# A change to a kernel

A Trainium2 kernel in raw Bass for eight cores. Each change is traced through the code before it is run; then its result is given, and at the end why.

## The inputs

From the reference program:

~~~python
D_MODEL = 1024
BATCH = 4
SEQ = 4096
DEPTH = 1
DEC_BATCH = 32
DEC_SEQ = 8
PAST_LEN = 8192
PAGE_SIZE = 128
N_DA_HEADS = 4
DA_DK = 64
DA_DV = 128
DA_WIDTH = N_DA_HEADS * DA_DV
QK_WIDTH = N_DA_HEADS * 2 * DA_DK
N_SG_GROUPS = 4
SG_CH = (D_MODEL - DA_WIDTH) // N_SG_GROUPS
SG_WIDTH = N_SG_GROUPS * SG_CH
CHUNK = 128
IN_WIDTH = 2 * QK_WIDTH + DA_WIDTH + 2 * SG_WIDTH
MIX_WIDTH = DA_WIDTH + SG_WIDTH
N_BUCKETS = 32
MAX_DISTANCE = 128
Q_BLOCK = 128
N_EXPERT_GROUPS = 4
EXPERTS_PER_GROUP = 4
N_EXPERTS = N_EXPERT_GROUPS * EXPERTS_PER_GROUP
TOP_K_IN_GROUP = 2
D_EXPERT = 512
N_MOD = 6
EPS = 1e-6
def setup_inputs(seed: int = 0) -> dict:
    key = jax.random.key(seed)
    ks = jax.random.split(key, 32)
    n_pages = PAST_LEN // PAGE_SIZE
    n_pool = (DEC_BATCH * n_pages * 5) // 4
    f32 = jnp.float32
    def nrm(k, shape, s):
        return jax.random.normal(k, shape, f32) * s
    page_table = jax.random.permutation(ks[6], n_pool)[:DEC_BATCH * n_pages]
    page_table = page_table.reshape(DEC_BATCH, n_pages).astype(jnp.int32)
    return {
        'x_prompt': nrm(ks[0], (BATCH, SEQ, D_MODEL), 1.0),
        'x_sample': nrm(ks[1], (DEC_BATCH, DEC_SEQ, D_MODEL), 1.0),
        'c_prompt': nrm(ks[2], (BATCH, D_MODEL), 1.0),
        'c_sample': nrm(ks[3], (DEC_BATCH, D_MODEL), 1.0),
        'cache_k': nrm(ks[4], (n_pool, DEPTH, PAGE_SIZE, N_DA_HEADS, 2 * DA_DK), 1.0),
        'cache_v': nrm(ks[5], (n_pool, DEPTH, PAGE_SIZE, N_DA_HEADS, DA_DV), 1.0),
        'page_table': page_table,
        'w_ada': nrm(ks[7], (DEPTH, D_MODEL, N_MOD * D_MODEL), 0.5 * D_MODEL ** -0.5),
        'b_ada': nrm(ks[8], (DEPTH, N_MOD * D_MODEL), 0.01),
        'w_in': nrm(ks[9], (DEPTH, D_MODEL, IN_WIDTH), D_MODEL ** -0.5),
        'w_o': nrm(ks[10], (DEPTH, MIX_WIDTH, D_MODEL), MIX_WIDTH ** -0.5),
        'lam_q1': nrm(ks[11], (DEPTH, DA_DK), 0.1),
        'lam_k1': nrm(ks[12], (DEPTH, DA_DK), 0.1),
        'lam_q2': nrm(ks[13], (DEPTH, DA_DK), 0.1),
        'lam_k2': nrm(ks[14], (DEPTH, DA_DK), 0.1),
        'g_subln': 1.0 + nrm(ks[15], (DEPTH, DA_DV), 0.02),
        'rel_bias': nrm(ks[16], (N_BUCKETS, N_DA_HEADS), 0.5),
        'g_sg_ln': 1.0 + nrm(ks[17], (DEPTH, N_SG_GROUPS, SG_CH), 0.02),
        'b_sg_ln': nrm(ks[18], (DEPTH, N_SG_GROUPS, SG_CH), 0.02),
        'w_s': nrm(ks[19], (DEPTH, N_SG_GROUPS, CHUNK, CHUNK), CHUNK ** -0.5),
        'b_s': 1.0 + nrm(ks[20], (DEPTH, N_SG_GROUPS, CHUNK), 0.1),
        'w_rg': nrm(ks[21], (DEPTH, D_MODEL, N_EXPERT_GROUPS), D_MODEL ** -0.5),
        'b_rg': nrm(ks[22], (DEPTH, N_EXPERT_GROUPS), 0.01),
        'w_re': nrm(ks[23], (DEPTH, D_MODEL, N_EXPERTS), D_MODEL ** -0.5),
        'b_re': nrm(ks[24], (DEPTH, N_EXPERTS), 0.01),
        'w_gate': nrm(ks[25], (DEPTH, N_EXPERTS, D_MODEL, D_EXPERT), D_MODEL ** -0.5),
        'w_up': nrm(ks[26], (DEPTH, N_EXPERTS, D_MODEL, D_EXPERT), D_MODEL ** -0.5),
        'w_down': nrm(ks[27], (DEPTH, N_EXPERTS, D_EXPERT, D_MODEL), D_EXPERT ** -0.5),
        'g_final': 1.0 + nrm(ks[28], (D_MODEL,), 0.02),
    }
~~~

## The kernel

This version passes the check below. Parts that the changes do not touch are left out, as marked.

~~~python
import numpy as np
import concourse.bass as bass
import concourse.mybir as mybir
F32 = mybir.dt.float32
BF16 = mybir.dt.bfloat16
I32 = mybir.dt.int32
AF = mybir.ActivationFunctionType
ALU = mybir.AluOpType
AX = mybir.AxisListType
_ESZ = {}
def _esz(dt):
    s = str(dt)
    if s not in _ESZ:
        if '32' in s:
            _ESZ[s] = 4
        elif '16' in s:
            _ESZ[s] = 2
        elif '64' in s:
            _ESZ[s] = 8
        else:
            _ESZ[s] = 1
    return _ESZ[s]
# ... lines 23 to 47 left out
    def __init__(self, id, eng, kind, fn):
        self.id = id
        self.eng = eng
        self.kind = kind
        self.fn = fn
        self.deps = {}
        self.marked = False
        self.rank = 0
        self.sem = None
        self.semval = 0
        self.waits = []
EPOCH = 2000
class Prog:
    def __init__(self, nc, n_dma_sems=40):
        self.nc = nc
        self.ops = []
        self.hist = {}
        self.n_dma_sems = n_dma_sems
        self.track_off = set()
    def _add(self, eng, kind, fn, reads, writes):
        op = Op(len(self.ops), eng, kind, fn)
        self.ops.append(op)
        for ap in reads:
            if ap is None or isinstance(ap, (int, float)):
                continue
            self._access(op, box(ap), False)
        for ap in writes:
            if ap is None:
                continue
            self._access(op, box(ap), True)
        return op
# ... lines 79 to 113 left out
    def mm(self, out, lhsT, rhs, start=True, stop=True, **kw):
        return self._add('pe', 'c', lambda e: e.matmul(out, lhsT, rhs, start=start, stop=stop, **kw),
                         [lhsT, rhs], [out])
    def tr(self, out, in_, ident):
        return self._add('pe', 'c', lambda e: e.transpose(out, in_, ident), [in_, ident], [out])
    def act(self, out, in_, func, bias=0.0, scale=1.0, accum_out=None):
        rd = [in_]
        if not isinstance(bias, (int, float)):
            rd.append(bias)
        if not isinstance(scale, (int, float)):
            rd.append(scale)
        kw = {}
        if accum_out is not None:
            kw['accum_out'] = accum_out
        return self._add('act', 'c', lambda e: e.activation(out, in_, func, bias=bias, scale=scale, **kw),
                         rd, [out, accum_out])
    def ts(self, eng, out, in0, s1, s2=None, op0=ALU.mult, op1=None, accum_out=None):
        rd = [in0]
        if not isinstance(s1, (int, float)):
            rd.append(s1)
        if s2 is not None and not isinstance(s2, (int, float)):
            rd.append(s2)
        kw = {}
        if op1 is not None:
            kw['op1'] = op1
        if accum_out is not None:
            kw['accum_out'] = accum_out
        return self._add(eng, 'c', lambda e: e.tensor_scalar(out, in0, s1, s2, op0, **kw), rd, [out, accum_out])
    def tt(self, eng, out, in0, in1, op):
        return self._add(eng, 'c', lambda e: e.tensor_tensor(out, in0, in1, op), [in0, in1], [out])
    def stt(self, eng, out, in0, scalar, in1, op0, op1):
        rd = [in0, in1]
        if not isinstance(scalar, (int, float)):
            rd.append(scalar)
        return self._add(eng, 'c', lambda e: e.scalar_tensor_tensor(out, in0, scalar, in1, op0, op1), rd, [out])
    def copy(self, eng, out, in_):
        if eng == 'act':
            return self._add('act', 'c', lambda e: e.copy(out, in_), [in_], [out])
        return self._add(eng, 'c', lambda e: e.tensor_copy(out, in_), [in_], [out])
    def red(self, eng, out, in_, op, axis=AX.X):
        return self._add(eng, 'c', lambda e: e.tensor_reduce(out, in_, axis, op), [in_], [out])
    def recip(self, out, in_):
        return self._add('dve', 'c', lambda e: e.reciprocal(out, in_), [in_], [out])
    def memset(self, eng, ap, val):
        return self._add(eng, 'c', lambda e: e.memset(ap, val), [], [ap])
    def dma(self, q, out, in_, extra_reads=(), **kw):
        kind = 'sw' if q == 'pool' else 'dma'
        return self._add(q, kind, lambda e: e.dma_start(out=out, in_=in_, **kw), [in_] + list(extra_reads), [out])
    def custom(self, eng, kind, fn, reads, writes):
        return self._add(eng, kind, fn, reads, writes)
    def emit(self):
# ... lines 165 to 183 left out
        def skip(p, op, typ):
            if p.kind != 'c':
                return False
            if p.eng == 'pe' and op.eng == 'pe' and op.kind == 'c':
                return True
            return False
# ... lines 190 to 225 left out
        with contextlib.ExitStack() as st:
            esem = {}
            for e in ['pe', 'act', 'dve', 'pool']:
                for k in range((cnt.get(e, 0) + EPOCH - 1) // EPOCH + 1):
                    esem[(e, k)] = st.enter_context(nc.semaphore('es_%s_%d' % (e, k)))
            dsem = [st.enter_context(nc.semaphore('ds_%d' % i)) for i in range(n_hw + n_sw)]
# ... lines 232 to 247 left out
            def _(eng):
                run('pe', eng)
            @block.scalar
            def _(eng):
                run('act', eng)
            @block.vector
            def _(eng):
                run('dve', eng)
            @block.gpsimd
            def _(eng):
                run('pool', eng)
            @block.sync
            def _(eng):
                run('sp', eng)
# ... lines 262 to 264 left out
D = 1024
EPS = 1e-6
LAM_INIT = 0.2
NCORES = 8
NEG = -30000.0
def _own_block(cpar, t):
    return 2 * t + ((t + cpar) % 2)
def _partner_block(cpar, t):
    return 2 * t + 1 - ((t + cpar) % 2)
def _pblk(t, pos):
    return (t // 2) * 4 + (t % 2) + 2 * pos
NT = 48
TPS = 12
def build_program(do_sample=True):
    nc = bass.Bass("TRN2", target_bir_lowering=False)
    def din(name, shape, dt=F32):
        return nc.dram_tensor(name, list(shape), dt, kind="ExternalInput").ap()
    def dout(name, shape, dt=F32):
        return nc.dram_tensor(name, list(shape), dt, kind="ExternalOutput").ap()
    xp = din("xp", [4096, D])
    xs = din("xs", [32, D])
    cin = din("cin", [5, D])
    w_ada = din("w_ada", [D, 6 * D])
    b_ada = din("b_ada", [1, 6 * D])
    w_in = din("w_in", [D, 2560])
# ... lines 290 to 332 left out
    x1scr = nc.dram_tensor("x1scr", [2176, D], F32, kind="Internal").ap()
    h2scr = nc.dram_tensor("h2scr", [2080, D], BF16, kind="Internal").ap()
    modscr = nc.dram_tensor("modscr", [5, 2 * D], F32, kind="Internal").ap()
    wbscr = nc.dram_tensor("wbscr", [2048, 12288], BF16, kind="Internal").ap()
    yscr = nc.dram_tensor("yscr", [NT * 128, D], F32, kind="Internal").ap()
    P = Prog(nc)
    with contextlib.ExitStack() as st:
      if True:
            def sb(name, shape, dt):
                return st.enter_context(nc.sbuf_tensor("s_" + name, list(shape), dt))
            A1 = sb("A1", [128, 52480], BF16)
            A2 = sb("A2", [128, 20480], BF16)
            idb = sb("idb", [128, 128], BF16)
            idf = sb("idf", [128, 128], F32)
# ... lines 347 to 352 left out
            EB = sb("EB", [128, 5, 4, 128], BF16)
# ... lines 354 to 356 left out
            wrt = sb("wrt", [128, 8, 20], F32)
            brB = sb("brB", [128, 20], F32)
            sml = sb("sml", [128, 64], F32)
            ssb = sb("ssb", [128, 64], F32)
            xt = [sb("xt%d" % i, [128, D], F32) for i in range(2)]
            sq = sb("sq", [128, D], BF16)
            cst = sb("cst", [128, 8], F32)
            xn = [sb("xn%d" % i, [128, D], BF16) for i in range(4)]
            W3 = sb("W3", [128, 13312], BF16)
            QT = A1[:, 0:8192].rearrange("p (h t) -> p h t", h=4)
            SGT = A1[:, 8192:16384].rearrange("p (g t) -> p g t", g=4)
            KT = A1[:, 16384:32768].rearrange("p (h t) -> p h t", h=4)
            VS = A1[:, 32768:49408].rearrange("p (b h c) -> p b h c", b=32, h=4)
            TAIL = A1[:, 49408:52480].bitcast(F32)
            VH = [A1[:, 41088 + i * 2048:41088 + (i + 1) * 2048].bitcast(F32) for i in range(4)]
            SH2 = [VH[2], VH[3]] + [A1[:, 16384 + i * 4096:16384 + i * 4096 + 2048].bitcast(F32) for i in range(2)]
            xbf = [VH[0], VH[1]] + [A2[:, 8192 + i * 2048:8192 + (i + 1) * 2048].bitcast(F32) for i in range(2)]
            h2T4 = A1[:, 32768:40960].bitcast(F32).rearrange("p (k t) -> p k t", k=8)
            h2b = [A1[:, 24576 + i * 1024:24576 + (i + 1) * 1024] for i in range(2)]
            lgT = A1[:, 28672:29696].bitcast(F32)
            WST = [A1[:, i * 12288:(i + 1) * 12288] for i in range(4)]
            WIN = A2[:, 0:20480].rearrange("p (k n) -> p k n", k=8)
            WO = KT[:, :, 2048:4096].rearrange("p h (k n) -> p h k n", k=2)
            RTALL = A2[:, 16384:16384 + 2048].bitcast(F32)
            LG = RTALL[:, 0:340].rearrange("p (b n) -> p b n", b=17)
            RW = A2[:, 8192:16384].bitcast(F32)
            hTs = [W3[:, i * 4096:(i + 1) * 4096].rearrange("p (k t) -> p k t", k=8) for i in range(2)]
            stg = [W3[:, 8192 + i * 1024:8192 + (i + 1) * 1024].bitcast(F32) for i in range(3)]
            k16s = [W3[:, 11264 + i * 512:11264 + (i + 1) * 512] for i in range(2)]
            vlbs = [W3[:, 12288 + i * 512:12288 + (i + 1) * 512] for i in range(2)]
            sgc = TAIL[:, 0:512]
            sqv = TAIL[:, 512:1024]
# ... lines 389 to 394 left out
            su0 = A1[:, 0:5120].bitcast(F32)
            su1 = A1[:, 5120:6400].bitcast(F32)
            su2 = A1[:, 6400:6656].bitcast(F32)
            su3 = A1[:, 8192:10240].bitcast(F32)
            su4 = A1[:, 10240:12288].bitcast(F32)
            PT = [W3[:, i * 1024:(i + 1) * 1024].rearrange("p (m q) -> p m q", m=4) for i in range(4)]
            gt_b = [W3[:, 4096 + i * 2048:4096 + (i + 1) * 2048].rearrange("p (r d) -> p r d", r=4) for i in range(2)]
            o4 = [W3[:, 8192 + i * 1024:8192 + (i + 1) * 1024].bitcast(F32).rearrange("p (h c) -> p h c", h=4) for i in range(4)]
            epe = [W3[:, 12288 + i * 32:12288 + (i + 1) * 32].bitcast(F32) for i in range(4)]
            ept = W3[:, 12416:12672].bitcast(F32)
            epq = gtmp
            aoT = [W3[:, 10240 + i * 512:10240 + (i + 1) * 512].rearrange("p (h t) -> p h t", h=4) for i in range(2)]
            x1b = [W3[:, i * 2048:(i + 1) * 2048].bitcast(F32) for i in range(2)]
            xnf = [W3[:, 4096 + i * 2048:4096 + (i + 1) * 2048].bitcast(F32) for i in range(3)]
            tmpf = W3[:, 11264:13312].bitcast(F32)
            xg = [W3[:, i * 1024:(i + 1) * 1024] for i in range(3)]
            xT = [W3[:, 3072 + i * 1024:3072 + (i + 1) * 1024].rearrange("p (k t) -> p k t", k=8) for i in range(2)]
            hrow = [W3[:, 5120 + i * 512:5120 + (i + 1) * 512] for i in range(2)]
            hTt = [W3[:, 6144 + i * 512:6144 + (i + 1) * 512].rearrange("p (f t) -> p f t", f=4) for i in range(2)]
            silt = [W3[:, 7168 + i * 1024:7168 + (i + 1) * 1024].bitcast(F32) for i in range(2)]
            yst = [W3[:, 9216 + i * 2048:9216 + (i + 1) * 2048].bitcast(F32) for i in range(2)]
            pall = st.enter_context(nc.psum_tensor("pb", [128, 4096], F32))
            pb = [pall[:, i * 512:(i + 1) * 512] for i in range(8)]
            pbi = [0]
            nbanks = [8]
            def nextbank():
                b = pb[pbi[0] % nbanks[0]]
                pbi[0] += 1
                return b
            ssi = [0]
            def sscols(n=4):
                i = ssi[0] % 16
                ssi[0] += 1
                return ssb[:, i * 4:(i * 4 + n)]
            evi = [0]
            def evac_eng():
                evi[0] += 1
                return 'dve' if evi[0] % 2 else 'act'
            def affine(eng, out, in_, s_ap, b_ap):
                if eng == 'act':
                    P.act(out, in_, AF.Identity, bias=b_ap, scale=s_ap)
                else:
                    P.ts(eng, out, in_, s_ap, b_ap, op0=ALU.mult, op1=ALU.add)
            def pcopy(eng, out, in_):
                if eng == 'act':
                    P.act(out, in_, AF.Copy)
                else:
                    P.copy(eng, out, in_)
# ... lines 443 to 446 left out
            SMB = sb("SMB", [32, 512], BF16)
            cint = xt[0][0:5, :]
            P.dma('sp', cint, cin)
            P.dma('sp', idf[:], identf_in)
            P.dma('sp', idb[:], ident_in)
            P.dma('sp', selsb[:], sel_in)
            P.memset('dve', onesb[:], 1.0)
            P.memset('dve', cst[:, 0:1], -0.5)
            def ada_load(n):
                wa = wach[n] if n < 3 else wach[3 + n % 2]
                P.dma('pool', wa, w_ada[:, n * 512:(n + 1) * 512].rearrange("(k p) n -> p k n", p=128))
            for n in range(4):
                ada_load(n)
            for k in range(8):
                P.dma('pool', WIN[:, k, :], w_in[k * 128:(k + 1) * 128, :])
            ada_load(4)
            scs = xt[1][0:5, :]
            P.act(scs, cint, AF.Silu)
            b0 = nextbank()
            for kc in range(8):
                P.tr(b0[:, kc * 5:(kc + 1) * 5], scs[:, kc * 128:(kc + 1) * 128], idf[0:5, 0:5])
            scT = cT[:].rearrange("p (k r) -> p k r", k=8)
            P.copy('dve', scT, b0[:, 0:40].rearrange("p (k r) -> p k r", k=8))
            def ada(n):
                wa = wach[n] if n < 3 else wach[3 + n % 2]
                P.dma('sp', bac[0:5, :], b_ada[:, n * 512:(n + 1) * 512].to_broadcast([5, 512]))
                bk = nextbank()
                for kc in range(8):
                    P.mm(bk[0:5, :], scT[:, kc, :], wa[:, kc, :], start=(kc == 0), stop=(kc == 7))
                P.tt('dve', mrow[0:5, :], bk[0:5, :], bac[0:5, :], ALU.add)
                if n >= 4 and n + 2 < 12:
                    ada_load(n + 2)
                part, c0 = n // 2, (n % 2) * 512
                if part < 2:
                    bk2 = nextbank()
                    for j in range(4):
                        P.tr(bk2[:, j * 5:(j + 1) * 5], mrow[0:5, j * 128:(j + 1) * 128], idf[0:5, 0:5])
                    P.ts('dve', modT[:, n * 4:(n + 1) * 4, :], bk2[:, 0:20].rearrange("p (k r) -> p k r", k=4),
                         1.0 * part, None, op0=ALU.add)
                elif part in (3, 4):
                    if part == 4:
                        P.ts('dve', mrow[0:5, :], mrow[0:5, :], 1.0, None, op0=ALU.add)
                    P.dma('sp', modscr[:, (n - 6) * 512:(n - 5) * 512], mrow[0:5, :])
                else:
                    Gp, Gs = (G1p, G1s) if part == 2 else (G2p, G2s)
                    bk3 = nextbank()
                    P.mm(bk3[:], selsb[0:5, 0:128], mrow[0:5, :])
                    P.copy('dve', Gp[:, c0:c0 + 512], bk3[:])
                    bk4 = nextbank()
                    P.mm(bk4[0:32, :], selsb[0:5, 128:160], mrow[0:5, :])
                    P.copy('dve', Gs[:, c0:c0 + 512], bk4[0:32, :])
            def xload(i):
                P.dma('sp', xt[i % 2][:], xp[i * 128:(i + 1) * 128, :])
            P.dma('sp', su0, biasg)
            P.dma('sp', su1, maskg)
            P.dma('sp', sml[:, 12:16], b31_in.to_broadcast([128, 4]))
# ... lines 503 to 509 left out
            P.dma('sp', bsSB[:], bsS_in.to_broadcast([128, 128]))
            P.dma('sp', brB[:], br_in.to_broadcast([128, 20]))
            P.dma('sp', wrt[:], wr_in.rearrange("(k p) n -> p k n", p=128))
            P.dma('sp', gT[:, 0:4], gsgT_in)
# ... lines 514 to 539 left out
            def norm_rows(x_ap, rows, out_ap, junk):
                s = sscols(4)
                P.act(junk, x_ap, AF.Square, accum_out=s[0:rows, 0:1])
                P.act(s[0:rows, 1:2], s[0:rows, 0:1], AF.Sqrt, bias=EPS, scale=1.0 / D)
                P.recip(s[0:rows, 2:3], s[0:rows, 1:2])
                P.ts('dve', out_ap, x_ap, s[0:rows, 2:3], None, op0=ALU.mult)
# ... lines 546 to 565 left out
            ppi = [0]
            def prepass(n, after=None):
                for _ in range(n):
                    e = ppi[0]
                    if e == 64:
                        return
                    ppi[0] += 1
                    P.dma('pool', wbscr[e * 32:(e + 1) * 32, :].rearrange("p (a b) -> p a b", a=6),
                          w_exp[e * 32:(e + 1) * 32, :].rearrange("p (a b) -> p a b", a=6),
                          extra_reads=[] if after is None else [after])
            def norms(src, t0, col):
                v = nsq[:].rearrange("p (h t) -> p h t", h=4)
                P.tt('dve', v, src[:, :, t0:t0 + 128], src[:, :, t0:t0 + 128], ALU.mult)
                for h in range(4):
                    P.mm(bNorm[:, col + h:col + h + 1], v[:, h, :], onesb[:, 0:1])
            def norm_blk(g, j):
                if g < 8:
                    i = g * 4 + j
                    norm_rows(xt[i % 2][:], 128, xn[j][:], xn[j][:])
                    if i + 2 < 32:
                        xload(i + 2)
                    elif i == 30:
                        P.dma('sp', xt[0][0:32, :], xs)
                elif j == 0:
                    norm_rows(xt[0][0:32, :], 32, xn[0][0:32, :], xn[0][0:32, :])
# ... lines 591 to 612 left out
            def stage_out(dst, bank):
                t_ = stg[sti[0] % 3]
                sti[0] += 1
                P.act(t_, bank[:], AF.Copy)
                P.dma('sp', dst, t_)
            def rows_mm(bank, hT, c0, j):
                for dk in range(8):
                    P.mm(bank[:], hT[:, dk, j * 128:(j + 1) * 128], WIN[:, dk, c0:c0 + 512], start=(dk == 0), stop=(dk == 7))
            def cols_mm(bank, hT, c0, t0):
                for h2 in range(2):
                    for dk in range(8):
                        P.mm(bank[:, h2 * 256:(h2 + 1) * 256], WIN[:, dk, c0 + h2 * 128:c0 + (h2 + 1) * 128], hT[:, dk, t0:t0 + 256],
                             start=(dk == 0), stop=(dk == 7))
            for n in range(4):
                ada(n)
            ada_load(5)
            xload(0)
            xload(1)
            for j in range(4):
                norm_blk(0, j)
            for dkp in range(4):
# ... lines 634 to 710 left out
            SK = sb("SK", [128, 4, 32], BF16)
            SVs = [xn[1 + s_ // 2][0:8, (s_ % 2) * 512:(s_ % 2 + 1) * 512] for s_ in range(4)]
            SQ = sb("SQ", [128, 4, 32], BF16)
            SGS = sb("SGS", [128, 4, 32], BF16)
# ... lines 715 to 784 left out
            def s_stage(j):
                c, h, u, sp_list = units[j]
                col0 = max(u - 2 * c, 0) * 128
                ps_ = pall[:, (j % 2) * 1024:(j % 2 + 1) * 1024].rearrange("p (m q) -> p m q", m=4)
                pt_ = PT[j % 4]
                for pos in range(2):
                    pblk = _pblk(u, pos)
                    for m in range(2):
                        P.mm(ps_[:, m * 2 + pos, col0:256], KT[m * 64:(m + 1) * 64, h, pblk * 128:(pblk + 1) * 128],
                             QT[m * 64:(m + 1) * 64, h, c * 256 + col0:(c + 1) * 256])
                P.act(pt_[:, :, col0:256], ps_[:, :, col0:256], AF.Exp, bias=negC, scale=0.125)
            def bias_stage(j):
                c, h, u, sp_list = units[j]
                pt_ = PT[j % 4]
                for (pos, a, idx) in sp_list:
                    pv = pt_[:, :, a:a + 128].rearrange("p (m s) q -> p m s q", m=2)[:, :, pos, :]
                    P.tt('dve', pv, pv,
                         EB[:, idx, h:h + 1, :].to_broadcast([128, 2, 128]), ALU.mult)
# ... lines 803 to 818 left out
            def scale_out(item):
                out, o_, r = item
                P.tt('dve', out, o_, r.rearrange("p (h a) -> p h a", a=1).to_broadcast([128, 4, 128]), ALU.mult)
# ... lines 822 to 840 left out
            SAO = sb("SAO", [128, 4, 32], BF16)
            def sample_steps():
# ... lines 843 to 845 left out
                SBT = xn[0][:, 0:512].bitcast(F32).rearrange("p (r c) -> p r c", r=4)
                SBN = xn[0][:, 512:768].bitcast(F32)
# ... lines 848 to 850 left out
                QB = xn[3][:, 0:256].rearrange("p (s h c) -> p s h c", s=4, h=4)
                blkm = SMB[0:32, :]
                tmp = [xt[0][:, i * 512:(i + 1) * 512] for i in range(2)]
                MXP = xt[1][:, 0:512].rearrange("p (t c) -> p t c", c=64)
# ... lines 855 to 882 left out
                def gather(n):
                    if n >= len(groups):
                        return
                    table, col = groups[n]
                    dst = gt_f[n % 3]
                    off = bass.IndirectOffsetOnAxis(ap=idx[:, col:col + 1], axis=0)
                    P.custom('pool', 'sw',
                             lambda e: e.indirect_dma_start(out=dst, out_offset=None, in_=table, in_offset=off),
                             [idx[:, col:col + 1]], [dst])
                def cast(n):
                    if n >= len(groups):
                        return
                    P.copy('dve', gt_b[n % 2], gt_f[n % 3].rearrange("p (r d) -> p r d", r=4))
                    gather(n + 3)
# ... lines 897 to 901 left out
                for s_ in range(4):
# ... lines 903 to 941 left out
                    def probs(ch):
                        Sc = S_all[:, ch * 8:(ch + 1) * 8, :]
                        t_ = tmp[ch % 2].rearrange("p (t c) -> p t c", c=64)
                        P.tt('dve', t_, Sc, MB.rearrange("p (a c) -> p a c", a=1).to_broadcast([128, 8, 64]), ALU.subtract)
                        P.act(A2[:, ch * 1024:ch * 1024 + 512], tmp[ch % 2], AF.Exp)
# ... lines 947 to 977 left out
                    yield 0.5
                    P.ts('dve', osb[0:32, :], oc[0:32, :], sm2[0:32, 5:6], None, op0=ALU.mult)
                    yield 0.3
                    P.tr(bK[:, 0:32], osb[0:32, :], idf[0:32, 0:32])
                    P.ts('dve', SAO[:, :, s_ * 8:(s_ + 1) * 8], bK[:, 0:32].rearrange("p (h q) -> p h q", h=4), gsubc, None, op0=ALU.mult)
                    yield 0.3
            if do_sample:
# ... lines 985 to 987 left out
                P.memset('dve', SAO[:], 0.0)
                steps = iter(())
            jlate = 2 + max(j for j, un in enumerate(units) if un[0] == 4)
            def b2_load(t):
                if t < 16:
                    prow = _pblk(t, 0) * 128
                    P.dma('sp', xbf[t % 4], xp[prow:prow + 128, :])
                elif t == 16:
                    P.dma('sp', xbf[0][0:32, :], xs)
            STEPS_TOTAL = 4 * (33 + 1.2 + 27.2 + 1.6)
            uw = [1.0 if u < 2 * c + 1 else 0.6 for (c, h, u, sp) in units]
            usum, done = 0.0, 0.0
# ... lines 1000 to 1033 left out
            iotab = xn[2][:, 128:256]
            P.dma('sp', rc, rconst_in)
            P.dma('sp', lstr, lstr_in)
            P.dma('sp', iotab, iotab_in)
            P.memset('dve', LG[:, 16, :], 0.0)
            def b2_rows(t):
                bk = nextbank()
                bv = bk[:].bitcast(BF16)
                for h in range(4):
                    P.tr(bv[:, h * 128:(h + 1) * 128], QT[:, h, t * 128:(t + 1) * 128], idb[:])
                P.ts('dve', aoT[t % 2], bv[:, 0:512].rearrange("p (h t) -> p h t", h=4), gsubc, None, op0=ALU.mult)
            def b2_out(t):
                if t < 16:
                    rows, Gt, sh, sc = 128, G1p, SH2[0], SH2[1]
                    chunks = [aoT[t % 2][:, h, :] for h in range(4)] + [SGT[:, g, t * 128:(t + 1) * 128] for g in range(4)]
                else:
                    rows, Gt, sh, sc = 32, G1s, SH2[2], SH2[3]
                    chunks = [SAO[:, h, :] for h in range(4)] + [SGS[:, g, :] for g in range(4)]
                R = slice(0, rows)
                for half in range(2):
                    C = slice(half * 512, (half + 1) * 512)
                    bk = nextbank()
                    for fc in range(8):
                        P.mm(bk[R, :], chunks[fc], WO[:, fc // 2, fc % 2, C], start=(fc == 0), stop=(fc == 7))
                    P.tt('dve', tmpf[R, C], bk[R, :], Gt[R, C], ALU.mult)
                x1, xn_ = x1b[t % 2][R, :], xnf[t % 3][R, :]
                P.tt('dve', x1, tmpf[R, :], xbf[t % 4][R, :], ALU.add)
                b2_load(t + 4)
                P.dma('sp', x1scr[t * 128:t * 128 + rows, :], x1)
                s = sscols(4)
                P.act(sq[R, :], x1, AF.Square, accum_out=s[R, 0:1])
                P.act(s[R, 1:2], s[R, 0:1], AF.Sqrt, bias=EPS, scale=1.0 / D)
                def rest():
                    P.recip(s[R, 2:3], s[R, 1:2])
                    P.stt('dve', xn_, x1, s[R, 2:3], sc[R, :], ALU.mult, ALU.mult)
                    P.tt('dve', xn_, xn_, sh[R, :], ALU.add)
                    hb = h2b[t % 2]
                    P.copy('act', hb[R, :], xn_)
                    P.dma('sp', h2scr[t * 128:t * 128 + rows, :], hb[R, :])
                return rest
            def b2_turn(t):
                rows = 128 if t < 16 else 32
                o = (t % 4) * 128
                for hf in range(2):
                    bk = nextbank()
                    for d4 in range(4):
                        dk = hf * 4 + d4
                        P.tr(bk[:, d4 * 128:d4 * 128 + rows], xnf[t % 3][0:rows, dk * 128:(dk + 1) * 128], idf[0:rows, 0:rows])
                    pcopy('act', h2T4[:, hf * 4:(hf + 1) * 4, o:o + rows],
                          bk[:].rearrange("p (k t) -> p k t", k=4)[:, :, 0:rows])
            def b2_logits(t):
                if t < 16:
                    bk = nextbank()
                    for dk in range(8):
                        P.mm(bk[0:20, :], wrt[:, dk, :], h2T4[:, dk, :], start=(dk == 0), stop=(dk == 7))
                    P.copy('dve', lgT[0:20, :], bk[0:20, :])
                    return
                bk = nextbank()
                for dk in range(8):
                    P.mm(bk[0:32, 0:20], h2T4[:, dk, 0:32], wrt[:, dk, :], start=(dk == 0), stop=(dk == 7))
                P.tt('dve', LG[0:32, 16, :], bk[0:32, 0:20], brB[0:32, :], ALU.add)
            def b2_lgturn(t):
                bk = nextbank()
                for j in range(4):
                    P.tr(bk[:, j * 20:(j + 1) * 20], lgT[0:20, j * 128:(j + 1) * 128], idf[0:20, 0:20])
                P.tt('dve', LG[:, t - 3:t + 1, :], bk[:, 0:80].rearrange("p (b n) -> p b n", b=4),
                     brB[:].rearrange("p (a n) -> p a n", a=1).to_broadcast([128, 4, 20]), ALU.add)
            b2_rows(0)
            rest = None
            for i in range(21):
                if i + 1 < 16:
                    b2_rows(i + 1)
                if rest:
                    rest()
                    rest = None
                if i < 17:
                    rest = b2_out(i)
                if i >= 3 and (i - 3) % 4 == 3 and i - 3 < 16:
                    b2_logits(i - 3)
                if 0 <= i - 2 < 17:
                    b2_turn(i - 2)
                if i >= 4 and (i - 4) % 4 == 3 and i - 4 < 16:
                    b2_lgturn(i - 4)
                if i - 2 == 16:
                    b2_logits(16)
                if i >= 7:
                    prepass(1, LG[:, (i - 7) // 4 * 4, :])
            RB = A2[:, 0:8192]
            HL = A1[:, 49152:49152 + 34 * 2 * NT].rearrange("p (i k t) -> p i k t", k=2, t=NT)
            routed = router(P, LG, RW, RB, HL, rc, lstr, iotab, onesb, nextbank)
            w1, w2, slots, tok, widx = routed
            gfinF = A2[:, 16384:18432].bitcast(F32)
            P.dma('sp', gfinF, gfin_in.to_broadcast([128, D]))
            x1r = [A2[:, i * 2048:(i + 1) * 2048].bitcast(F32) for i in range(4)]
            def x1_load(blk):
                if blk < 17:
                    rows = 128 if blk < 16 else 32
                    P.dma('sp', x1r[blk % 4][0:rows, :], x1scr[blk * 128:blk * 128 + rows, :])
            for blk in range(4):
                x1_load(blk)
            def gather(dst, table, col, skip):
                kw = dict(bounds_check=2047, oob_is_err=False) if skip else {}
                P.custom('pool', 'sw',
                         lambda e: e.indirect_dma_start(out=dst, out_offset=None, in_=table,
                                                        in_offset=bass.IndirectOffsetOnAxis(ap=col, axis=0), **kw),
                         [col, table], [dst])
            order = [(i % 4) * TPS + i // 4 for i in range(NT)]
            banks = dict(G=[pb[0], pb[1]], U=[pb[2], pb[3]], X=[pb[4]], H=[pb[5]], Y=[pb[6], pb[7]])
            def load_x(i):
                gather(xg[i % 3], h2scr, tok[:, order[i]:order[i] + 1], False)
            def load_w(i):
                gather(WST[i % 4], wbscr, widx[:, order[i]:order[i] + 1], True)
            def x_turn(i):
                bv = banks['X'][0][:].bitcast(BF16)
                for dk in range(8):
                    P.tr(bv[:, dk * 128:(dk + 1) * 128], xg[i % 3][:, dk * 128:(dk + 1) * 128], idb[:])
                P.copy('dve', xT[i % 2], bv.rearrange("p (k t) -> p k t", k=8))
            def half(i, bank, off):
                W = WST[i % 4]
                for dk in range(8):
                    P.mm(bank[:], xT[i % 2][:, dk, :], W[:, off + dk * 512:off + (dk + 1) * 512],
                         start=(dk == 0), stop=(dk == 7))
            def gate(i):
                half(i, banks['G'][i % 2], 0)
            def up(i):
                bg, bu = banks['G'][i % 2], banks['U'][i % 2]
                P.act(silt[i % 2], bg[:], AF.Silu)
                half(i, bu, 4096)
                P.tt('dve', hrow[i % 2], silt[i % 2], bu[:], ALU.mult)
            def h_turn(i):
                bv = banks['H'][0][:].bitcast(BF16)
                for fc in range(4):
                    P.tr(bv[:, fc * 128:(fc + 1) * 128], hrow[i % 2][:, fc * 128:(fc + 1) * 128], idb[:])
                P.act(hTt[i % 2], bv[:, 0:512].rearrange("p (f t) -> p f t", f=4), AF.Copy)
            def down(i):
                W = WST[i % 4]
# ... lines 1170 to 1205 left out
            FB = [[A1[:, (j * 4 + k) * 2048:(j * 4 + k + 1) * 2048].bitcast(F32) for k in range(4)] for j in range(4)]
            stats = {}
            def fin_load(blk):
                if blk < 17:
                    rows = 128 if blk < 16 else 32
                    for k in range(2):
                        gather(FB[blk % 4][k][0:rows, :], yscr, slots[0:rows, k * 17 + blk:k * 17 + blk + 1], False)
# ... lines 1213 to 1225 left out
            def fin_out(blk):
                rows = 128 if blk < 16 else 32
                t_, o_ = [a_[0:rows, :] for a_ in FB[blk % 4][2:4]]
                s = stats.pop(blk)
                P.recip(s[0:rows, 2:3], s[0:rows, 1:2])
                P.stt('dve', o_, t_, s[0:rows, 2:3], gfinF[0:rows, :], ALU.mult, ALU.mult)
                P.dma('sp', yp[blk * 128:(blk + 1) * 128, :] if blk < 16 else ys, o_)
# ... lines 1233 to 1242 left out
def router(P, LG, RW, RB, hl, rc, lstr, iotab, onesb, nextbank):
    B = 17
    at = [0]
    def buf(n):
        a = RW[:, at[0]:at[0] + n]
        at[0] += n
        return a
# ... lines 1250 to 1254 left out
    sthr = rc[:, 80:129].rearrange("p (a t) -> p a t", a=1)
    bidx = rc[:, 160:194].rearrange("p (i a) -> p i a", a=1)
    lt16 = rc[:, 256:512].rearrange("p (e f) -> p e f", e=16)
    def b4(ap):
        return ap.to_broadcast([128, B, 4])
    lg = LG[:, :, 0:4]
    le = LG[:, :, 4:20].rearrange("p b (g j) -> p b g j", g=4)
    def tri(n, k):
        return buf(n * k).rearrange("p (b j) -> p b j", j=k)
    gmax, gm2, gsum, m1, m2, dd = [tri(B, 1) for _ in range(6)]
    gsel, t4, sel, mask1, mask2 = [tri(B, 4) for _ in range(5)]
    def first_max(out, src, mx, tmp):
        P.red('dve', mx[:, :, 0], src, ALU.max)
        P.tt('dve', out, src, b4(mx), ALU.is_equal)
        P.tt('dve', tmp, out, prio.to_broadcast([128, B, 4]), ALU.mult)
        P.red('dve', gm2[:, :, 0], tmp, ALU.max)
        P.tt('dve', out, tmp, b4(gm2), ALU.is_equal)
# ... lines 1272 to 1295 left out
    M = RB[:, 0:272].rearrange("p (b e) -> p b e", e=16)
# ... lines 1297 to 1299 left out
    P.mm(Rv, lstr, M, start=True, stop=False)
# ... lines 1301 to 1320 left out
    slot = buf(34)
# ... lines 1322 to 1325 left out
    sloti = buf(34).bitcast(I32)
    P.copy('dve', sloti, slot)
    cmpw = RB[:, 512:512 + 1536].bitcast(F32).rearrange("p (t e) -> p t e", e=16)
    P.tt('dve', cmpw, tid.to_broadcast([128, NT, 16]), tend.rearrange("p (a e) -> p a e", a=1).to_broadcast([128, NT, 16]), ALU.is_ge)
    ev = buf(NT)
    P.red('dve', ev, cmpw, ALU.add)
    P.ts('dve', ev, ev, 15.0, None, op0=ALU.min)
    same = buf(NT)
    ev4 = ev.rearrange("p (s t) -> p s t", s=4)
    same4 = same.rearrange("p (s t) -> p s t", s=4)
    P.memset('dve', same, 0.0)
    P.tt('dve', same4[:, :, 1:TPS], ev4[:, :, 1:TPS], ev4[:, :, 0:TPS - 1], ALU.is_equal)
    P.ts('dve', ev, ev, 128.0, pcol, op0=ALU.mult, op1=ALU.add)
    widx = buf(NT).bitcast(I32)
    P.stt('dve', widx, same, 4096.0, ev, ALU.mult, ALU.add)
    ge = RB[:, 512:512 + 3332].bitcast(F32).rearrange("p (i t) -> p i t", t=NT + 1)
    slot3 = slot.rearrange("p (i a) -> p i a", a=1)
    P.tt('dve', ge, slot3.to_broadcast([128, 34, NT + 1]), sthr.to_broadcast([128, 34, NT + 1]), ALU.is_ge)
    tix = buf(34)
    P.red('dve', tix, ge[:, :, 1:NT + 1], ALU.add)
    oht = RB[:, 3904:3904 + 1632].rearrange("p (i t) -> p i t", t=NT)
    P.tt('dve', oht, ge[:, :, 0:NT], ge[:, :, 1:NT + 1], ALU.subtract)
    P.stt('dve', slot, tix, -128.0, slot, ALU.mult, ALU.add)
    P.tt('dve', hl[:, :, 0, :], oht, bidx.to_broadcast([128, 34, NT]), ALU.mult)
    P.ts('dve', hl[:, :, 1, :], oht, pcol, None, op0=ALU.mult)
    bL = nextbank()
    Lv = bL[:, 0:2 * NT]
    ohp = [RB[:, 5632 + i * 128:5632 + (i + 1) * 128] for i in range(16)]
    for i in range(34):
        o = ohp[i % 16]
        P.ts('dve', o, iotab, slot[:, i:i + 1], None, op0=ALU.is_equal)
        P.mm(Lv, o, hl[:, i, :, :], start=(i == 0), stop=(i == 33))
    lo = buf(NT)
    P.copy('dve', lo, bL[:, NT:2 * NT])
    tok = buf(NT).bitcast(I32)
    P.stt('dve', tok, bL[:, 0:NT], 128.0, lo, ALU.mult, ALU.add)
    return w1, w2, sloti, tok, widx
def sample_attention(P, nc, L):
    raise NotImplementedError
def _t5_bucket_np(n):
    n = np.maximum(n, 0)
    nf = np.maximum(n, 1).astype(np.float32)
    large = 16 + (np.log(nf / 16) / np.log(128 / 16) * 16).astype(np.int32)
    large = np.minimum(large, 31)
    return np.where(n < 16, n, large)
_CACHE = {}
DO_SAMPLE = True
def kernel(x_prompt, x_sample, c_prompt, c_sample, cache_k, cache_v, page_table,
# ... lines 1374 to 1376 left out
    A = lambda a: np.ascontiguousarray(np.asarray(a))
# ... lines 1378 to 1382 left out
    nc, P = _CACHE[key]
# ... lines 1384 to 1414 left out
    def rows(w):
        e, k, n = w.shape
        return w.reshape(e, k // 128, 128, n).transpose(0, 2, 1, 3).reshape(e * 128, -1)
# ... lines 1418 to 1432 left out
        w_ada=A(w_ada)[0], b_ada=A(b_ada), w_in=A(w_in)[0], w_o=A(w_o)[0], lam4=lam4,
# ... lines 1434 to 1483 left out
        m.update(xp=xpc, xs=np.ascontiguousarray(x_sample[4 * c:4 * c + 4].reshape(32, D)), cin=cinc, biasg=bg, maskg=mg)
# ... lines 1485 to 1490 left out
    R = list(res.results) + [res.results[0]] * (NCORES - ncr)
# ... lines 1492 to 1512 left out
~~~

## The check

Each version is built for the chip and then run in the instruction-level simulator with its race detector on. The run must end, and the outputs must be finite and agree with the reference within bounds. A version can fail by a data race, a semaphore race, a deadlock, NaN or inf, wrong values, a read of memory that it has not written, or a refusal by the build. The simulator fills memory that was never written with NaN and refuses most reads of bytes that still belong to an earlier tile. The race detector takes semaphore waits and drains, with what follows from them, as order. Queue order serves between TensorE's matmuls and transposes, except in the row-tile case below; on another engine it does not order a compute instruction's write after an earlier compute instruction's read, whatever the distance. It also counts as data races, when nothing orders them, two engines on one PSUM bank and 32-partition quadrant, reads included; two matmuls from different row tiles of one tiling mode into one bank and quadrant; and two Pool instructions in which different Q7 cores both read or both write the same 16 partitions, the cores being counted from each operand's start partition. A wait on an engine's compute instruction covers its earlier compute instructions. Most reads of SBUF or PSUM bytes last written under another tensor's name are refused, padding included.

## Change 1, to the kernel above

~~~diff
--- before.py
+++ after.py
@@ -370,9 +370,10 @@
             TAIL = A1[:, 49408:52480].bitcast(F32)
             VH = [A1[:, 41088 + i * 2048:41088 + (i + 1) * 2048].bitcast(F32) for i in range(4)]
             SH2 = [VH[2], VH[3]] + [A1[:, 16384 + i * 4096:16384 + i * 4096 + 2048].bitcast(F32) for i in range(2)]
-            xbf = [VH[0], VH[1]] + [A2[:, 8192 + i * 2048:8192 + (i + 1) * 2048].bitcast(F32) for i in range(2)]
+            xbf = [VH[0], VH[1]] + [A2[:, i * 2048:(i + 1) * 2048].bitcast(F32) for i in range(2)]
             h2T4 = A1[:, 32768:40960].bitcast(F32).rearrange("p (k t) -> p k t", k=8)
             h2b = [A1[:, 24576 + i * 1024:24576 + (i + 1) * 1024] for i in range(2)]
+            h2b += [A2[:, 12288 + i * 1024:12288 + (i + 1) * 1024] for i in range(2)]
             lgT = A1[:, 28672:29696].bitcast(F32)
             WST = [A1[:, i * 12288:(i + 1) * 12288] for i in range(4)]
             WIN = A2[:, 0:20480].rearrange("p (k n) -> p k n", k=8)
@@ -405,6 +406,7 @@
             epq = gtmp
             aoT = [W3[:, 10240 + i * 512:10240 + (i + 1) * 512].rearrange("p (h t) -> p h t", h=4) for i in range(2)]
             x1b = [W3[:, i * 2048:(i + 1) * 2048].bitcast(F32) for i in range(2)]
+            x1b += [A2[:, 4096 + i * 2048:4096 + (i + 1) * 2048].bitcast(F32) for i in range(2)]
             xnf = [W3[:, 4096 + i * 2048:4096 + (i + 1) * 2048].bitcast(F32) for i in range(3)]
             tmpf = W3[:, 11264:13312].bitcast(F32)
             xg = [W3[:, i * 1024:(i + 1) * 1024] for i in range(3)]
@@ -455,11 +457,26 @@
             def ada_load(n):
                 wa = wach[n] if n < 3 else wach[3 + n % 2]
                 P.dma('pool', wa, w_ada[:, n * 512:(n + 1) * 512].rearrange("(k p) n -> p k n", p=128))
-            for n in range(4):
-                ada_load(n)
-            for k in range(8):
-                P.dma('pool', WIN[:, k, :], w_in[k * 128:(k + 1) * 128, :])
-            ada_load(4)
+            af = [A1[:, 32768 + i * 8192:32768 + (i + 1) * 8192].bitcast(F32) for i in range(2)]
+            wf = [W3[:, i * 5120:(i + 1) * 5120].bitcast(F32) for i in range(2)]
+            def ada_f32(n):
+                P.dma('sp', af[n % 2].rearrange("p (k n) -> p k n", k=8),
+                      w_ada[:, n * 512:(n + 1) * 512].rearrange("(k p) n -> p k n", p=128))
+            def ada_cast(n):
+                for hf in range(2):
+                    pcopy('act' if hf else 'dve', wach[n % 3][:, hf * 4:hf * 4 + 4, :],
+                          af[n % 2][:, hf * 2048:(hf + 1) * 2048].rearrange("p (k n) -> p k n", k=4))
+            def win_f32(k):
+                P.dma('sp', wf[k % 2], w_in[k * 128:(k + 1) * 128, :])
+            def win_cast(k):
+                for a_, b_, en in ((0, 1664, 'dve'), (1664, 2560, 'act')):
+                    pcopy(en, WIN[:, k, a_:b_], wf[k % 2][:, a_:b_])
+            ada_f32(0)
+            ada_f32(1)
+            win_f32(0)
+            win_f32(1)
+            def xload(i):
+                P.dma('sp', xt[i % 2][:], xp[i * 128:(i + 1) * 128, :])
             scs = xt[1][0:5, :]
             P.act(scs, cint, AF.Silu)
             b0 = nextbank()
@@ -468,7 +485,7 @@
             scT = cT[:].rearrange("p (k r) -> p k r", k=8)
             P.copy('dve', scT, b0[:, 0:40].rearrange("p (k r) -> p k r", k=8))
             def ada(n):
-                wa = wach[n] if n < 3 else wach[3 + n % 2]
+                wa = wach[n % 3] if n < 4 else wach[3 + n % 2]
                 P.dma('sp', bac[0:5, :], b_ada[:, n * 512:(n + 1) * 512].to_broadcast([5, 512]))
                 bk = nextbank()
                 for kc in range(8):
@@ -495,8 +512,20 @@
                     bk4 = nextbank()
                     P.mm(bk4[0:32, :], selsb[0:5, 128:160], mrow[0:5, :])
                     P.copy('dve', Gs[:, c0:c0 + 512], bk4[0:32, :])
-            def xload(i):
-                P.dma('sp', xt[i % 2][:], xp[i * 128:(i + 1) * 128, :])
+            for n in range(4):
+                ada_cast(n)
+                if n < 2:
+                    ada_f32(n + 2)
+                ada(n)
+                for k in (2 * n, 2 * n + 1):
+                    win_cast(k)
+                    if k + 2 < 8:
+                        win_f32(k + 2)
+                if n == 1:
+                    xload(0)
+                    xload(1)
+            ada_load(4)
+            ada_load(5)
             P.dma('sp', su0, biasg)
             P.dma('sp', su1, maskg)
             P.dma('sp', sml[:, 12:16], b31_in.to_broadcast([128, 4]))
@@ -623,11 +652,6 @@
                     for dk in range(8):
                         P.mm(bank[:, h2 * 256:(h2 + 1) * 256], WIN[:, dk, c0 + h2 * 128:c0 + (h2 + 1) * 128], hT[:, dk, t0:t0 + 256],
                              start=(dk == 0), stop=(dk == 7))
-            for n in range(4):
-                ada(n)
-            ada_load(5)
-            xload(0)
-            xload(1)
             for j in range(4):
                 norm_blk(0, j)
             for dkp in range(4):
@@ -988,12 +1012,15 @@
                 P.memset('dve', SAO[:], 0.0)
                 steps = iter(())
             jlate = 2 + max(j for j, un in enumerate(units) if un[0] == 4)
-            def b2_load(t):
-                if t < 16:
-                    prow = _pblk(t, 0) * 128
-                    P.dma('sp', xbf[t % 4], xp[prow:prow + 128, :])
-                elif t == 16:
-                    P.dma('sp', xbf[0][0:32, :], xs)
+            seq = [0, 1, 16] + list(range(2, 16))
+            def b2_load(p):
+                if p < 17:
+                    t = seq[p]
+                    if t < 16:
+                        prow = _pblk(t, 0) * 128
+                        P.dma('sp', xbf[p % 4], xp[prow:prow + 128, :])
+                    else:
+                        P.dma('sp', xbf[p % 4][0:32, :], xs)
             STEPS_TOTAL = 4 * (33 + 1.2 + 27.2 + 1.6)
             uw = [1.0 if u < 2 * c + 1 else 0.6 for (c, h, u, sp) in units]
             usum, done = 0.0, 0.0
@@ -1042,7 +1069,8 @@
                 for h in range(4):
                     P.tr(bv[:, h * 128:(h + 1) * 128], QT[:, h, t * 128:(t + 1) * 128], idb[:])
                 P.ts('dve', aoT[t % 2], bv[:, 0:512].rearrange("p (h t) -> p h t", h=4), gsubc, None, op0=ALU.mult)
-            def b2_out(t):
+            def b2_out(p):
+                t = seq[p]
                 if t < 16:
                     rows, Gt, sh, sc = 128, G1p, SH2[0], SH2[1]
                     chunks = [aoT[t % 2][:, h, :] for h in range(4)] + [SGT[:, g, t * 128:(t + 1) * 128] for g in range(4)]
@@ -1056,9 +1084,9 @@
                     for fc in range(8):
                         P.mm(bk[R, :], chunks[fc], WO[:, fc // 2, fc % 2, C], start=(fc == 0), stop=(fc == 7))
                     P.tt('dve', tmpf[R, C], bk[R, :], Gt[R, C], ALU.mult)
-                x1, xn_ = x1b[t % 2][R, :], xnf[t % 3][R, :]
-                P.tt('dve', x1, tmpf[R, :], xbf[t % 4][R, :], ALU.add)
-                b2_load(t + 4)
+                x1, xn_ = x1b[p % 4][R, :], xnf[p % 3][R, :]
+                P.tt('dve', x1, tmpf[R, :], xbf[p % 4][R, :], ALU.add)
+                b2_load(p + 4)
                 P.dma('sp', x1scr[t * 128:t * 128 + rows, :], x1)
                 s = sscols(4)
                 P.act(sq[R, :], x1, AF.Square, accum_out=s[R, 0:1])
@@ -1067,31 +1095,33 @@
                     P.recip(s[R, 2:3], s[R, 1:2])
                     P.stt('dve', xn_, x1, s[R, 2:3], sc[R, :], ALU.mult, ALU.mult)
                     P.tt('dve', xn_, xn_, sh[R, :], ALU.add)
-                    hb = h2b[t % 2]
+                    hb = h2b[p % 4]
                     P.copy('act', hb[R, :], xn_)
                     P.dma('sp', h2scr[t * 128:t * 128 + rows, :], hb[R, :])
                 return rest
-            def b2_turn(t):
+            def b2_turn(p):
+                t = seq[p]
                 rows = 128 if t < 16 else 32
-                o = (t % 4) * 128
+                o = (t % 4) * 128 if t < 16 else 256
                 for hf in range(2):
                     bk = nextbank()
                     for d4 in range(4):
                         dk = hf * 4 + d4
-                        P.tr(bk[:, d4 * 128:d4 * 128 + rows], xnf[t % 3][0:rows, dk * 128:(dk + 1) * 128], idf[0:rows, 0:rows])
+                        P.tr(bk[:, d4 * 128:d4 * 128 + rows], xnf[p % 3][0:rows, dk * 128:(dk + 1) * 128], idf[0:rows, 0:rows])
                     pcopy('act', h2T4[:, hf * 4:(hf + 1) * 4, o:o + rows],
                           bk[:].rearrange("p (k t) -> p k t", k=4)[:, :, 0:rows])
             def b2_logits(t):
-                if t < 16:
+                if t < 12:
                     bk = nextbank()
                     for dk in range(8):
                         P.mm(bk[0:20, :], wrt[:, dk, :], h2T4[:, dk, :], start=(dk == 0), stop=(dk == 7))
                     P.copy('dve', lgT[0:20, :], bk[0:20, :])
                     return
+                rows, o = (128, (t % 4) * 128) if t < 16 else (32, 256)
                 bk = nextbank()
                 for dk in range(8):
-                    P.mm(bk[0:32, 0:20], h2T4[:, dk, 0:32], wrt[:, dk, :], start=(dk == 0), stop=(dk == 7))
-                P.tt('dve', LG[0:32, 16, :], bk[0:32, 0:20], brB[0:32, :], ALU.add)
+                    P.mm(bk[0:rows, 0:20], h2T4[:, dk, o:o + rows], wrt[:, dk, :], start=(dk == 0), stop=(dk == 7))
+                P.tt('dve', LG[0:rows, t, :], bk[0:rows, 0:20], brB[0:rows, :], ALU.add)
             def b2_lgturn(t):
                 bk = nextbank()
                 for j in range(4):
@@ -1100,24 +1130,25 @@
                      brB[:].rearrange("p (a n) -> p a n", a=1).to_broadcast([128, 4, 20]), ALU.add)
             b2_rows(0)
             rest = None
-            for i in range(21):
-                if i + 1 < 16:
-                    b2_rows(i + 1)
+            for i in range(20):
+                if i + 1 < 17 and seq[i + 1] < 16:
+                    b2_rows(seq[i + 1])
                 if rest:
                     rest()
                     rest = None
                 if i < 17:
                     rest = b2_out(i)
-                if i >= 3 and (i - 3) % 4 == 3 and i - 3 < 16:
-                    b2_logits(i - 3)
+                lt = seq[i - 3] if 3 <= i else -1
+                if lt >= 12 or (lt >= 0 and lt % 4 == 3):
+                    b2_logits(lt)
                 if 0 <= i - 2 < 17:
                     b2_turn(i - 2)
-                if i >= 4 and (i - 4) % 4 == 3 and i - 4 < 16:
-                    b2_lgturn(i - 4)
-                if i - 2 == 16:
-                    b2_logits(16)
-                if i >= 7:
-                    prepass(1, LG[:, (i - 7) // 4 * 4, :])
+                lt = seq[i - 4] if 4 <= i < 19 else -1
+                if 0 <= lt < 12 and lt % 4 == 3:
+                    b2_lgturn(lt)
+                if i >= 8:
+                    prepass(1, LG[:, (i - 8) // 4 * 4, :])
+            prepass(64)
             RB = A2[:, 0:8192]
             HL = A1[:, 49152:49152 + 34 * 2 * NT].rearrange("p (i k t) -> p i k t", k=2, t=NT)
             routed = router(P, LG, RW, RB, HL, rc, lstr, iotab, onesb, nextbank)
@@ -1338,13 +1369,13 @@
     P.ts('dve', ev, ev, 128.0, pcol, op0=ALU.mult, op1=ALU.add)
     widx = buf(NT).bitcast(I32)
     P.stt('dve', widx, same, 4096.0, ev, ALU.mult, ALU.add)
-    ge = RB[:, 512:512 + 3332].bitcast(F32).rearrange("p (i t) -> p i t", t=NT + 1)
-    slot3 = slot.rearrange("p (i a) -> p i a", a=1)
-    P.tt('dve', ge, slot3.to_broadcast([128, 34, NT + 1]), sthr.to_broadcast([128, 34, NT + 1]), ALU.is_ge)
+    oht = RB[:, 3904:3904 + 1632].rearrange("p (i t) -> p i t", t=NT)
+    ti = buf(34).bitcast(I32)
     tix = buf(34)
-    P.red('dve', tix, ge[:, :, 1:NT + 1], ALU.add)
-    oht = RB[:, 3904:3904 + 1632].rearrange("p (i t) -> p i t", t=NT)
-    P.tt('dve', oht, ge[:, :, 0:NT], ge[:, :, 1:NT + 1], ALU.subtract)
+    P.ts('dve', ti, sloti, 7, None, op0=ALU.arith_shift_right)
+    P.copy('dve', tix, ti)
+    P.tt('dve', oht, tix.rearrange("p (i a) -> p i a", a=1).to_broadcast([128, 34, NT]),
+         rc[:, 32:80].rearrange("p (a t) -> p a t", a=1).to_broadcast([128, 34, NT]), ALU.is_equal)
     P.stt('dve', slot, tix, -128.0, slot, ALU.mult, ALU.add)
     P.tt('dve', hl[:, :, 0, :], oht, bidx.to_broadcast([128, 34, NT]), ALU.mult)
     P.ts('dve', hl[:, :, 1, :], oht, pcol, None, op0=ALU.mult)
~~~

### Trace

Step 1. The hunks, in order.
- `xbf[2..3]` move from A2[8192:12288] to A2[0:4096]. `h2b[2..3]` are added at A2[12288:14336], and `x1b[2..3]` at A2[4096:8192].
- New setup staging: `af` at A1[32768:49152], `wf` at W3[0:10240], with fp32 loads on `sp` and casts on DVE and ACT. `xload` is defined earlier.
- `ada` takes `wach[n % 3]` for n < 4. The first four `ada` calls, the WIN casts and `xload(0)`, `xload(1)` move up, as do `ada_load(4)` and `ada_load(5)`.
- `b2_load`, `b2_out` and `b2_turn` are indexed by position through `seq`. `b2_logits` gets a row-major form for t >= 12.
- The loop has 20 trips, `prepass` starts at i = 8, and `prepass(64)` is added.
- Router: `ge` is replaced by a shift right by 7 and a comparison with `rc[:, 32:80]`.

Step 2. Does the staging overwrite itself? The width of `af[i]` is 8192 bf16 = 4096 fp32 = 8 x 512, the size of one ada chunk. Trip n=0: `ada_cast(0)` reads af[0] in halves k 0..3 and 4..7 into wach[0], then `ada_f32(2)` refills af[0]. n=1 refills af[1] with chunk 3. n=2 casts chunk 2 from af[0], and n=3 casts chunk 3 from af[1] into wach[0]. `ada(3)` reads `wach[n % 3]`, which is wach[0]. Its earlier reader `ada(0)` was added before the cast, and both accesses go through `_access`, so the order is recorded there.

Step 3. WIN: `wf[i]` is 5120 bf16 = 2560 fp32, one full row. n=0 casts k=0 and 1 and loads k=2 and 3; n=2 casts 4 and 5 and loads 6 and 7; n=3 casts 6 and 7 and `k + 2 < 8` stops it. Columns 0:1664 and 1664:2560 cover 2560. All eight rows are written before phase A reads them. SBUF to SBUF copies that cast are legal on DVE and ACT, and the fp32 loads need no cast, so `sp` is allowed (the Trainium skill, the DMA page, ties only cast and accumulate to GpSimd).

Step 4. Could `af` or `wf` cover `wach`? The placement of `wach` is left out, so no overlap is shown. `af` ends at 49152, below TAIL at 49408, and VS lies there for later use. `wach[3]` and `wach[4]` are loaded only after the last fp32 cast, so these two cannot spoil a staged chunk.

Step 5. `xload(0)` now comes in trip n=1. xt[0] held `cint`, read by the Silu; xt[1] held `scs`, read by the eight transposes. Both readers are emitted earlier. Does the left-out setup use xt as scratch afterwards? The printed scratch views are su0 to su4 in A1[0:12288]; the rest is not visible.

Step 6. `ada_load(4)` fills wach[3] and `ada_load(5)` fills wach[4]. `ada(4)` later reads `wach[3 + 0]` and queues chunk 6 after its matmuls. The parity agrees.

Step 7. The B2 order: seq = 0, 1, 16, 2, ..., 15. i=0 builds rows 1. i=1 sees seq[2] = 16 and builds none. i=2 builds rows 2 into aoT[0], whose last reader was `b2_out(0)`. i=3 builds rows 3 into aoT[1] and outputs tile 2 from aoT[0]. At i=15 rows 15 is built, and at i=16 it is output. No aoT tile is replaced before use.

Step 8. xbf: position 2 loads `xs` into xbf[2][0:32], and `b2_out(2)` reads xbf[2][0:32]. Position p+4 reloads the same slot after the add; p=12 loads position 16, and p=13 stops at `p < 17`. The first calls are in left-out lines; the arguments 0 to 3 keep a meaning as positions. Whether the sample scratch still needs A2[0:4096] at those calls depends on left-out code; the printed `probs` writes A2 from `ch * 1024`, so that region is live during sample attention.

Step 9. Tile 16 is output third. Are its inputs ready? The B2 loop itself loads no `SH2`, so SH2[2..3] cannot depend on a load between tiles 0 and 15. SAO is written by the sample generator; no sample step is advanced inside the B2 loop, so moving the tile within the loop skips no writer. SGS and G1s come from earlier phases.

Step 10. h2T4 columns. Tile 16 is turned at i=4 into 256:288. At i=5, `lt = seq[2] = 16` runs its logits from `o = 256`, before `b2_turn(3)` puts tile 2 at 256:384. Tile 3 (p=4) is turned at i=6. `b2_logits(3)` at i=7 reads four full tiles before tile 4 overwrites columns 0:128. lgT is turned at i=8.

Step 11. The middle and last trips. Tile 11 is p=12: turned at i=14, logits at i=15, then tile 12 is turned at i=15. Logits 12 run at i=16 on o=0, and `b2_lgturn(11)` also at i=16. Tile 15 is p=16: output at i=16, rest at i=17, turned at i=18, logits at i=19, the last trip. LG gets blocks 0..11 by lgturn, 12..15 directly and 16 rows 0:32 over its memset. The direct matmul has K=128, M=128, N=20: legal, one bank.

Step 12. Slots x1b and h2b: four each. xnf[p % 3] is written at p+1, turned at p+2 and rewritten at p+4. x1b[2..3] ends at 8192, and h2b[2..3] lies below LG at 16384. Between these buffers there is no overlap. RB and RW later cover them, with accesses recorded by `P`.

Step 13. Prepass: at i=8 the marker is LG block 0, written by lgturn(3) in that trip; at i=12 block 4; at i=16 block 8. Twelve calls run, then `prepass(64)` continues until `e == 64`. Every wbscr slice is written before the weight gathers, which list `table` as a read.

Step 14. Router. Old tix counts the thresholds at most slot; with 128-slot tiles that is floor(slot / 128). `sloti` is an int32 copy written before the new read, and shifting by 7 gives the same floor. Slots past 6144 give tix >= 48, which matches none of 0..47, as the old difference gave zero. The Trainium skill (DVE scalar operands) gives arithmetic shifts as an ALU operation; it describes bit-mode immediates as raw patterns. The int 7 stays a Python int through `P.ts`, and input and output are both int32.

Step 15. What is `rc[:, 32:80]`? It is 48 columns, directly before `sthr` at 80. `tid`, of NT entries, is defined in left-out lines. Multiples of 128 would duplicate `sthr`, so tile numbers 0..47 are the consistent content, though this is not printed. `buf` adds 34 columns to RW's 4096, and the oht range RB[3904:5536] is unchanged, ending before `ohp` at 5632.

Step 16. PSUM: each `nextbank` use is evacuated through a recorded access, and the direct logits form one accumulation group in its own bank. The changed rotation keeps no bank open across another group there.

Step 17. Weighing. No printed line gives a fault. The riskiest new access is tile 16 at h2T4 columns 256:288, closed by `b2_logits(lt)` standing before `b2_turn(i - 2)` at i=5. What remains lies in left-out placement: `wach`, the first `b2_load` calls and the rc constants. The forecast is a pass.

Verdict before the run: it passes the check (chance of passing: 80 in 100).

### Result

The version passed the check. It also gave the right result on a Trainium2 chip.

## Why change 1 passed

A near version produced NaN or inf:

~~~text
NonfiniteError: wbscr has 393216 nan elements, 25% of the runs that the gather moves
~~~

From that version to this one:

~~~diff
--- before.py
+++ after.py
@@ -1149,4 +1149,5 @@
                 if i >= 8:
                     prepass(1, LG[:, (i - 8) // 4 * 4, :])
+            prepass(64)
             RB = A2[:, 0:8192]
             HL = A1[:, 49152:49152 + 34 * 2 * NT].rearrange("p (i k t) -> p i k t", k=2, t=NT)
~~~

Every 32-row slice of `wbscr` must be written before the expert gathers read it. This rule comes from the code and the message.

Each `prepass` step copies `w_exp[e * 32:(e + 1) * 32, :]`, so 2048 rows need 64 steps. The old loop offered calls at i = 7..20, 14 in all; the new one offers i = 8..19, 12 in all.

The near version lacks only `prepass(64)`. Its 393216 NaN elements are 32 x 12288, exactly one slice. The last step, e = 63, covers rows 2016..2047. The 25% likely means 32 of the 128 rows of expert 15 (1920..2047), since `widx` is built as `ev` times 128 plus `pcol`.

If the left-out calls are unchanged, 63 steps ran, so 51 came before the loop. The passing kernel had 51 + 14 = 65 chances, one spare, and `if e == 64: return` absorbed it. The 51 is inferred, not printed.

`prepass(64)` stands before `router` and the weight gathers, and continues from `ppi[0]` until that return, whatever the earlier count. The gather lists `table` among its reads. The version passed in the simulator and, separately, gave the right result on the chip.

The trace in hindsight. Step 13 decided it: "`prepass(64)` continues until `e == 64`" closes the real risk. It did not count that the loop lost two calls, nor that one slice would otherwise stay unwritten. One side remark is false: Step 1 says that `ada_load(4)` moves up, but the diff takes it from before the Silu to after the loop of the first four `ada` calls, so it moves down; only `ada_load(5)` moves up. Step 13's twelve calls, i = 8..19, and the markers at i = 8, 12 and 16 recount correctly.

Steps 4, 5, 8 and 15 rested on left-out lines: the placement of `wach`, later scratch use of `xt`, the first `b2_load` calls, and `rc[:, 32:80]`, whose tile numbers were a guess. The pass shows that none of them broke this run; the contents of `rc` remain unprinted.

To carry over. When a change alters the trips or start of a loop that also issues background copies, count the copies against the total needed, or find the drain that completes them before the first reader.
